# A change to a kernel

A Trainium2 kernel in raw Bass. Each change is traced through the code before it is run; then its result is given, and at the end why.

## The inputs

From the reference program:

~~~python
D_MODEL = 1024
BATCH = 1
SEQ = 512
DEPTH = 1
HG_HEADS = 4
HG_KDIM = 128
HG_VDIM = 128
HG_WIDTH = HG_HEADS * HG_VDIM
HG_FDIM = HG_HEADS * HG_KDIM
HG_CHUNK = 64
ATT_HEADS = 4
ATT_HEAD_DIM = 128
ATT_WIDTH = ATT_HEADS * ATT_HEAD_DIM
IDX_HEADS = 8
IDX_DIM = 64
INDEX_TOPK_MAX = 256
QUERY_BLOCK = 128
D_MIX = HG_WIDTH + ATT_WIDTH
ROPE_THETA = 500000.0
ROPE_FRACTION = 4
D_FF = -(-8 * D_MODEL // (3 * 256)) * 256
N_MOD = 6
EPS = 1e-6
IN_SIZES = (HG_FDIM, HG_FDIM, HG_WIDTH, HG_WIDTH,
            ATT_WIDTH, ATT_WIDTH, ATT_WIDTH,
            IDX_HEADS * IDX_DIM, IDX_DIM, IDX_HEADS)
D_IN = sum(IN_SIZES)
kernel_name = "hymba_hgrn2_dsa_block"
_drawn_inputs = setup_inputs
def setup_inputs(seed: int = 0) -> dict:
    key = jax.random.key(seed)
    ks = jax.random.split(key, 20)
    nrm = lambda k, shape, s: jax.random.normal(k, shape, jnp.float32) * s
    gain = lambda k, shape: 1.0 + 0.02 * jax.random.normal(k, shape, jnp.float32)
    x = nrm(ks[0], (BATCH, SEQ, D_MODEL), 1.0)
    c = nrm(ks[1], (BATCH, D_MODEL), 1.0)
    positions = (jnp.arange(SEQ, dtype=jnp.int32)[None, :]
                 + jax.random.randint(ks[2], (BATCH, 1), 0, 4096, dtype=jnp.int32))
    return {
        "x": x,
        "c": c,
        "positions": positions,
        "w_ada": nrm(ks[3], (DEPTH, D_MODEL, N_MOD * D_MODEL), 0.5 * D_MODEL ** -0.5),
        "b_ada": nrm(ks[4], (DEPTH, N_MOD * D_MODEL), 0.01),
        "norm_pre_mix": gain(ks[5], (DEPTH, D_MODEL)),
        "norm_post_mix": gain(ks[6], (DEPTH, D_MODEL)),
        "norm_pre_ffn": gain(ks[7], (DEPTH, D_MODEL)),
        "norm_post_ffn": gain(ks[8], (DEPTH, D_MODEL)),
        "w_in": nrm(ks[9], (DEPTH, D_MODEL, D_IN), D_MODEL ** -0.5),
        "hgrn_lower_bound": nrm(ks[10], (DEPTH + 1, HG_FDIM), 1.0),
        "hgrn_out_norm": gain(ks[11], (DEPTH, HG_WIDTH)),
        "idx_k_norm_w": gain(ks[12], (DEPTH, IDX_DIM)),
        "idx_k_norm_b": nrm(ks[13], (DEPTH, IDX_DIM), 0.02),
        "w_out": nrm(ks[14], (DEPTH, D_MIX, D_MODEL), D_MIX ** -0.5),
        "w_ffn_in": nrm(ks[15], (DEPTH, D_MODEL, 2 * D_FF), D_MODEL ** -0.5),
        "w_ffn_out": nrm(ks[16], (DEPTH, D_FF, D_MODEL), D_FF ** -0.5),
    }
def setup_inputs(seed=0):
    import zlib
    import numpy as np
    out = dict(_drawn_inputs(seed))
    spreads = {}
    factors = {'b_ada': 3.092,
     'norm_pre_mix': 4.832,
     'norm_post_mix': 8.0,
     'norm_pre_ffn': 22.583,
     'norm_post_ffn': 35.699,
     'hgrn_out_norm': 8.0,
     'idx_k_norm_w': 8.0,
     'idx_k_norm_b': 8.0}
    for name, (base, spread) in spreads.items():
        noise = np.random.default_rng([zlib.crc32(name.encode()), seed]).standard_normal(out[name].shape)
        drawn = base * np.exp(spread * noise) if base else spread * noise
        out[name] = __import__('jax').numpy.asarray(drawn.astype(out[name].dtype))
    for name, factor in factors.items():
        out[name] = (out[name] * factor).astype(out[name].dtype)
    return out
~~~

## The kernel

This version passes the check below. Parts that the changes do not touch are left out, as marked.

~~~python
from contextlib import ExitStack
import numpy as np
import concourse.bass as bass
from concourse import mybir
P = 128
D_MODEL = 1024
SEQ = 512
HG_HEADS = 4
ATT_HEADS = 4
HEAD = 128
IDX_HEADS = 8
IDX_DIM = 64
# ... lines 13 to 21 left out
IK_COLS = IDX_DIM + IDX_HEADS
# ... lines 23 to 29 left out
IDX_COLS = IDX_HEADS * IDX_DIM + IK_COLS
# ... lines 31 to 38 left out
def build(nc, x, c, positions, w_ada, b_ada, norm_pre_mix, norm_post_mix, norm_pre_ffn, norm_post_ffn, w_in,
# ... lines 40 to 44 left out
    with ctx:
        def sb(name, cols, dt=f32, parts=P):
            return ctx.enter_context(nc.sbuf_tensor(name, [parts, cols], dt))
        def sem(name):
            return ctx.enter_context(nc.semaphore(name))
# ... lines 50 to 55 left out
        res = sb("res", 5376)
# ... lines 57 to 65 left out
        ident = sb("ident", P)
        ones = sb("ones", P)
        dup = sb("dup", P)
        swap_idx = sb("swap_idx", P)
        prm_rows = sb("prm_rows", P)
        c_rows = sb("c_rows", P, parts=KT)
        prm = sb("prm", N_PRM)
        rc = sb("rc", 4)
        knorm = sb("knorm", 2)
        mod = sb("mod", 48)
        scale_mix, scale_ffn = sb("scale_mix", KT), sb("scale_ffn", KT)
        silu_k = sb("silu_k", 1)
        hg_par = sb("hg_par", 3 * HG_HEADS)
        hp, hp_out = sb("hp", 2), sb("hp_out", 1)
        lb_diff = sb("lb_diff", HG_HEADS)
        eps = sb("eps", 1)
        w_tok = sb("w_tok", IDX_HEADS * TT)
        ss, rstd = sb("ss", 16), sb("rstd", 8)
        top8 = sb("top8", 24)
        mx, nmx, rs, ri = sb("mx", TT), sb("nmx", TT), sb("rs", TT), sb("ri", TT)
        def part(t, at, n=SEQ):
            return t[:, at:at + n]
        f_, q_sig, q_raw, g_sig, g_raw, q_f, k_b, tot, i_t, i_tok, o_sq, o_rstd, o_n = (
            part(act, n * SEQ) for n in range(13))
        att_hg = act[:, 13 * SEQ:13 * SEQ + 2560]
        at_diag = att_hg.rearrange("p (c x) -> p c x", x=SEQ + P)[:, :, 0:P]
        xn = part(act, 0, TT * D_MODEL)
        xt = part(mix, 0, KT * SEQ)
        junk_x = part(res, 4096, 1024)
        h32 = [part(act, n) for n in (4096, 4608, 9728, 10752)]
        junk = part(act, 5120, 1024)
        y_tmp = [part(act, 4096), part(act, 4608)]
        sum_gate_mix, sum_gate_ffn = part(act, 10240, D_MODEL), part(res, 4096, D_MODEL)
        sum_shift, sum_scale = part(rope, D_MODEL, D_MODEL), part(rope, 0, D_MODEL)
        ang = [part(score, 0), part(score, SEQ), part(bias, P), part(bias, P + SEQ)]
# ... lines 101 to 107 stand in the diff
        blk = part(res, 5120, P)
        pt = part(res, 0, 2048)
        aq, ak, av, av_tok = part(res, 2048), part(res, 2560), part(res, 3072), part(res, 3584)
        p_off = [4096, 4224, 4480, 4864]
        probs = [part(res, p_off[t], P * (t + 1)) for t in range(TT)]
        gate_mix = part(score, 0, 1024)
        s_off = [None, 0, 256, 640]
        b_off = [0, 128, 384, 768]
        sc_t = [None] + [part(score, s_off[t], P * (t + 1)) for t in range(1, TT)]
        bias_t = [part(bias, b_off[t], P * (t + 1)) for t in range(TT)]
        cos_h, sin_h, cos_i, sin_i = (part(rope, n * SEQ) for n in range(4))
        sum_slot = [part(adaw, 0, 2048), part(act, 6656, 2048)]
        tail_slot = part(adaw, D_MODEL, D_MODEL)
        silu_g = [part(adaw, 0), part(adaw, SEQ)]
        start_slot = [part(adaw, 0, 2048), part(act, 4096, 2048), part(act, 6144, 2048), part(act, 8192, 2048),
                      part(act, 0, 2048), part(act, 2048, 2048), part(adaw, 0, 2048), part(act, 4096, 2048)]
        ps = [ctx.enter_context(nc.psum_tensor(f"ps{b}", [P, SEQ], f32)) for b in range(8)]
        const_step, consts = sem("const_step"), sem("consts")
        c_loaded, c_mm, masks_ok = sem("c_loaded"), sem("c_mm"), sem("masks_ok")
        prm_loaded, pos_loaded = sem("prm_loaded"), sem("pos_loaded")
        x_loaded = [sem(f"x_loaded{t}") for t in range(TT)]
        start_loaded = [sem(f"start_loaded{n}") for n in range(START_ADA)]
        x_again = sem("x_again")
        prm_mm, prm_ok, silu_ok, lbd_ok, lb_ok = (sem(n) for n in ("prm_mm", "prm_ok", "silu_ok", "lbd_ok", "lb_ok"))
        small = sem("small")
        sum_loaded, sum_used = [sem(f"sum_loaded{n}") for n in range(2)], sem("sum_used")
        mix_zero, ffn_zero, mix_bias, ffn_bias = (sem(n) for n in ("mix_zero", "ffn_zero", "mix_bias", "ffn_bias"))
        post_loaded, tail_loaded, tail_k = sem("post_loaded"), sem("tail_loaded"), sem("tail_k")
        ada_used, mod_ok, scale_ok = sem("ada_used"), sem("mod_ok"), sem("scale_ok")
        start_rows, start_cols, start_mod, start_scale = (sem(n) for n in (
            "start_rows", "start_cols", "start_mod", "start_scale"))
        ada_sum = sem("ada_sum")
        w_loaded = [sem(f"w_loaded{s}") for s in range(4)]
        hi_ok, lo_ok, group_done = sem("hi_ok"), sem("lo_ok"), sem("group_done")
        idx_done, idx_raw = sem("idx_done"), sem("idx_raw")
        ang_step, sin_ok = sem("ang_step"), sem("sin_ok")
        ss_ok, ln_ok, rstd_ok, xn_ok = sem("ss_ok"), sem("ln_ok"), sem("rstd_ok"), sem("xn_ok")
        xt_mm, h32_even, h32_odd, hhi_ok, hlo_ok = (sem(n) for n in (
# ... lines 146 to 151 stand in the diff
            "ikn_step", "ikn_ok", "ikd_mm", "ik_ok", "wt_mm", "wt_ok"))
        sc_mm, sc_relu, sc_acc, causal_ok = sem("sc_mm"), sem("sc_relu"), sem("sc_acc"), sem("causal_ok")
        top_max, top_rep, bias_ok = sem("top_max"), sem("top_rep"), sem("bias_ok")
        f_sig, f_ok, hp_ok, q_ok, i_raw, iv_mm, iv_ok, g_ok = (sem(n) for n in (
            "f_sig", "f_ok", "hp_ok", "q_ok", "i_raw", "iv_mm", "iv_ok", "g_ok"))
        outer_out, blk_out, at_zero = sem("outer_out"), sem("blk_out"), sem("at_zero")
        lvl_ready, lvl_mm, lvl_out, tot_ok = sem("lvl_ready"), sem("lvl_mm"), sem("lvl_out"), sem("tot_ok")
        o_mm, osq_ok, oss_mm, oln_ok, ors_ok, on_ok, hg_out = (sem(n) for n in (
            "o_mm", "osq_ok", "oss_mm", "oln_ok", "ors_ok", "on_ok", "hg_out"))
        a_raw, a_swap, a_t, a_rope, v_mm, v_ok = (sem(n) for n in ("a_raw", "a_swap", "a_t", "a_rope", "v_mm", "v_ok"))
        lg_mm, lg_ok, nm_ok, exp_ok, ri_ok, p_ok, pt_mm, pt_ok, pv_mm, att_out = (sem(n) for n in (
            "lg_mm", "lg_ok", "nm_ok", "exp_ok", "ri_ok", "p_ok", "pt_mm", "pt_ok", "pv_mm", "att_out"))
        raw_taken, tile_done, yb_ok = sem("raw_taken"), sem("tile_done"), sem("yb_ok")
        gate_mm, gate_ok = sem("gate_mm"), sem("gate_ok")
        xs_hi, xs_ok = sem("xs_hi"), sem("xs_ok")
        ysq_ok, yln_ok, yrs_ok, yt_ok, res_ok = (sem(n) for n in ("ysq_ok", "yln_ok", "yrs_ok", "yt_ok", "res_ok"))
        h_free = sem("h_free")
        silu_done, act_ok = [sem(f"silu_done{v}") for v in range(2)], [sem(f"act_ok{v}") for v in range(2)]
        stored = sem("stored")
        sp_waits, ve_waits, te_waits = sem("sp_waits"), sem("ve_waits"), sem("te_waits")
        block = ctx.enter_context(nc.Block())
        @block.sync
        def _(sp):
            def wait_apart(s, value):
                sp.wait_ge(s, value)
                sp.sem_inc(sp_waits, 1)
            sp.dma_start(c_rows[:, :], c.rearrange("o (n p) -> (o n) p", p=P)).then_inc(c_loaded, 16)
            for t in range(TT):
                sp.dma_start(xr[:, t * D_MODEL:(t + 1) * D_MODEL], x[0, t * P:(t + 1) * P, :]).then_inc(x_loaded[t], 16)
            def load_start_ada(n):
                pair, half = n // 2, n % 2
                slot = start_slot[n].rearrange("p (k n) -> p k n", k=4)
                for a, col in enumerate((0, D_MODEL)):
                    sp.dma_start(slot[:, :, a * 2 * P:(a + 1) * 2 * P],
                                 w_ada[0].rearrange("(k p) n -> p k n", p=P)[
                                     :, 4 * half:4 * half + 4, col + pair * 2 * P:col + (pair + 1) * 2 * P]
# ... lines 188 to 196 left out
            for at, src, count in rows:
                sp.dma_start(prm_rows[at:at + count, :],
                             src.rearrange("o (n p) -> (o n) p", p=P)).then_inc(prm_loaded, 16)
# ... lines 200 to 204 left out
            sp.dma_start(knorm[0:IDX_DIM, 0:1], idx_k_norm_w.rearrange("o p -> p o")).then_inc(pos_loaded, 16)
            sp.dma_start(knorm[0:IDX_DIM, 1:2], idx_k_norm_b.rearrange("o p -> p o")).then_inc(pos_loaded, 16)
# ... lines 207 to 218 left out
                sp.wait_ge(ada_used, n - 5)
                load_start_ada(n)
            for k in (6, 7):
                sp.wait_ge(lo_ok, k - 3)
                load_idx(k)
            def load_cols(src, col, n, slot):
                sp.dma_start(w_raw[slot][:, 0:KT * n].rearrange("p (k n) -> p k n", k=KT),
                             src[0].rearrange("(k p) n -> p k n", p=P)[:, :, ds(col, n)]).then_inc(w_loaded[slot], 16)
            def load_rows(src, k, slot):
                sp.dma_start(w_raw[slot][:, :], src[0][ds(k * P, P), :]).then_inc(w_loaded[slot], 16)
            hg_cols = (COL_F, COL_Q, COL_I, COL_G)
            def load_hg(h, j):
                wait_apart(lo_ok, h * 4 + (G_HG - 3 + j))
                load_cols(w_in, h * P + hg_cols[j], P, j)
            def load_att(h, j):
                wait_apart(lo_ok, h * 3 + (G_ATT - 2 + j))
                load_cols(w_in, h * P + (COL_AQ, COL_AK, COL_AV)[j], P, j)
            def load_out(k):
                sp.wait_ge(lo_ok, G_OUT - 2 + min(k, 2) if k < 4 else G_OUT - 3 + k)
                load_rows(w_out, k, k % 4)
            w_ada_k = w_ada[0].rearrange("(k p) n -> p k n", p=P)
            def load_sum(n):
                col = (2, 3, 4)[n // 4] * D_MODEL
                if n == 0:
                    sp.wait_ge(ada_used, START_ADA)
                elif n == 1:
                    sp.wait_ge(o_mm, HG_HEADS)
                else:
                    sp.wait_ge(sum_used, 2 * n - 2)
                sp.dma_start(sum_slot[n % 2].rearrange("p (k n) -> p k n", k=2),
                             w_ada_k[:, 2 * (n % 4):2 * (n % 4) + 2, col:col + D_MODEL]).then_inc(sum_loaded[n % 2], 16)
            def load_tail(k):
                wait_apart(sum_used, k + SUMS)
                sp.dma_start(tail_slot, w_ada[0][ds(k * P, P), 5 * D_MODEL:6 * D_MODEL]).then_inc(tail_loaded, 16)
            for j in range(4):
# ... lines 254 to 259 stand in the diff
                load_hg(s + 2, 0)
                load_hg(s + 2, 1)
            load_hg(3, 2)
            load_hg(3, 3)
            load_sum(0)
            sp.wait_ge(mix_zero, 1)
            sp.dma_start(sum_gate_mix[0:1, :], b_ada[0:1, 2 * D_MODEL:3 * D_MODEL]).then_inc(mix_bias, 16)
            load_att(0, 0)
            load_att(0, 1)
            load_att(0, 2)
            for j in range(3):
                load_att(1, j)
            load_sum(1)
            load_att(2, 0)
            load_att(2, 1)
            load_sum(2)
            load_att(2, 2)
            load_sum(3)
            load_att(3, 0)
            sp.wait_ge(bias_ok, TT - 1)
            sp.dma_start(gate_mix, norm_post_mix.broadcast_to([P, D_MODEL])).then_inc(post_loaded, 16)
            sp.dma_start(gate_ffn[:, :], norm_post_ffn.broadcast_to([P, D_MODEL])).then_inc(post_loaded, 16)
            load_att(3, 1)
            load_sum(4)
            load_att(3, 2)
            load_sum(5)
            load_sum(6)
            load_out(0)
            load_out(1)
            load_sum(7)
            load_out(2)
            load_out(3)
            load_sum(8)
            for k in range(4, KT):
                load_out(k)
            load_sum(9)
# ... lines 296 to 302 left out
            def load_fin(i):
                for u, (tile, half) in enumerate(((0, 0), (0, 1), (1, 0), (1, 1))):
                    wait_apart(lo_ok, i * 4 + (G_FIN - 3 + u))
                    load_cols(w_ffn_in, i * 256 + (half * D_FF + tile * P), P, u)
# ... lines 307 to 323 left out
        def _(pool):
# ... lines 325 to 329 left out
            step(pool.memset(ones[:, :], 1.0))
            step(pool.memset(eps[:, :], EPS))
            step(pool.affine_select(out=ident[:, :], in_=ones[:, :], compare_op=ALU.is_equal, fill=0.0, base=0,
                                    pattern=[[-1, P]], channel_multiplier=1))
            step(pool.memset(silu_pad[:, :], 0.0))
            for half in range(2):
                step(pool.tensor_copy(dup[0:IDX_DIM, half * IDX_DIM:(half + 1) * IDX_DIM],
                                      ident[0:IDX_DIM, 0:IDX_DIM]))
            step(pool.memset(swap_idx[:, :], 0.0))
            for lo in range(2):
                v = swap_idx[:, :].rearrange("p (b n) -> p b n", b=2)[:, :, 8 * lo:8 * lo + 8]
                step(pool.affine_select(out=v, in_=v, compare_op=ALU.not_equal, fill=1.0, base=0 if lo else -8,
                                        pattern=[[-IDX_DIM, 2], [-1, 8]], channel_multiplier=1))
            step(pool.memset(bias_t[0], 0.0))
            step(pool.affine_select(out=bias_t[0], in_=bias_t[0], compare_op=ALU.is_ge, fill=NEG, base=0,
                                    pattern=[[-1, P]], channel_multiplier=1))
            pool.memset(top8[:, :], 0.0).then_inc(consts, 1)
            def level_mask(n):
                h, nb = 1 << n, P >> (n + 1)
                m = masks[:, n * P:(n + 1) * P]
                v = m.rearrange("p (b two h) -> p b two h", b=nb, two=2)
                step(pool.memset(m, 1.0))
                step(pool.memset(v[:, :, 0, :], 0.0))
                step(pool.affine_select(out=m, in_=m, compare_op=ALU.is_ge, fill=0.0, base=0,
                                        pattern=[[-2 * h, nb], [0, 2 * h]], channel_multiplier=1))
                step(pool.affine_select(out=m, in_=m, compare_op=ALU.is_ge, fill=0.0, base=h - 1,
                                        pattern=[[2 * h, nb], [0, 2 * h]], channel_multiplier=-1))
            for m in range(5):
                level_mask(m)
            for j in range(4):
                rows = slice(32 * j, 32 * j + 32)
                step(pool.tensor_copy(block_masks[rows, 0:32], ident[rows, rows]))
                step(pool.tensor_copy(block_masks[rows, 32:192].rearrange("p (m c) -> p m c", m=5),
                                      masks[rows, :].rearrange("p (m c) -> p m c", m=5)[:, :, rows]))
            pool.sem_inc(masks_ok, 1)
# ... lines 365 to 370 stand in the diff
            pool.memset(sum_gate_ffn, 0.0).then_inc(ffn_zero, 1)
        @block.scalar
        def _(sc):
            def split_hi(slot, use, free, n=1024):
                sc.wait_ge(w_loaded[slot], use * 16 + 16)
                if free is not None:
                    sc.wait_ge(group_done, free)
                sc.activation(w_hi[slot][:, 0:n], w_raw[slot][:, 0:n], ACT.Copy).then_inc(hi_ok, 1)
            sc.wait_ge(c_mm, 1)
            sc.wait_ge(const_step, 4)
            sc.activation(silu_pad[:, :].rearrange("p (k m) -> p k m", k=KT)[:, :, 0], ps[6][:, 0:KT],
                          ACT.Silu).then_inc(silu_ok, 1)
            def row_stats(seen, t):
                n = TT * seen + t
                if seen:
                    sc.wait_ge(res_ok, 2 * (t + 1))
                    sc.wait_ge(ysq_ok, 2 * min(t + 2, TT))
                else:
                    sc.wait_ge(x_loaded[t], 16)
                if n:
                    sc.wait_ge(ss_ok, n)
                sc.activation(junk if seen else junk_x, xr[:, t * D_MODEL:(t + 1) * D_MODEL], ACT.Square,
                              accum_out=ss[:, t:t + 1]).then_inc(ss_ok, 1)
                sc.wait_ge(ss_ok, n + 1)
                sc.activation(rstd[:, t:t + 1], ss[:, t:t + 1], ACT.Ln, scale=1.0 / D_MODEL,
                              bias=eps[:, :]).then_inc(ln_ok, 1)
                sc.wait_ge(ln_ok, n + 1)
                sc.activation(rstd[:, t:t + 1], rstd[:, t:t + 1], ACT.Exp, scale=-0.5).then_inc(rstd_ok, 1)
            def norm_hi(shift_at, scale_cols):
                for k in range(0, KT, 2):
                    n = KT + k
                    sc.wait_ge(xt_mm, n + 2)
                    if k >= 4:
                        sc.wait_ge(hlo_ok, n - 2)
                    sc.activation(h32[(k + 1) % 4], ps[k + 1][:, :], ACT.Identity, scale=scale_cols[:, k + 1:k + 2],
# ... lines 406 to 435 left out
            def sines(kind):
                for n in (2 * kind, 2 * kind + 1):
                    sc.wait_ge(ang_step, (25, 27, 12, 14)[n])
                    sc.activation((cos_h, sin_h, cos_i, sin_i)[n], ang[n], ACT.Sin).then_inc(sin_ok, 1)
# ... lines 440 to 453 left out
            for at, n in enumerate(IDX_ORDER):
# ... lines 455 to 457 left out
                else:
                    sc.wait_ge(idx_done, at + 1)
                sc.activation(ikw[0:rows, :] if n == 4 else iq[:, n * SEQ:(n + 1) * SEQ], ps[n][0:rows, :],
                              ACT.Copy).then_inc(idx_raw, 1)
            split_hi(2, U_HG[2], G_HG - 1)
            sc.wait_ge(wt_mm, 1)
            sc.activation(w_tok[:, :], ps[4][:, 0:IDX_HEADS * TT], ACT.Copy,
                          scale=float(IDX_HEADS ** -0.5 * IDX_DIM ** -0.5)).then_inc(wt_ok, 1)
            sc.wait_ge(ikc_ok, 1)
            sc.activation(relu[0][0:IDX_DIM, :], r_tmp[0:IDX_DIM, :], ACT.Square).then_inc(iksq_ok, 1)
            sc.wait_ge(ikv_mm, 1)
            sc.activation(relu[1][0:IDX_DIM, :], ps[7][0:IDX_DIM, :], ACT.Ln, scale=1.0 / IDX_DIM,
                          bias=eps[0:IDX_DIM, :]).then_inc(ikln, 1)
            sc.wait_ge(ikln, 1)
            sc.activation(relu[1][0:IDX_DIM, :], relu[1][0:IDX_DIM, :], ACT.Exp, scale=-0.5).then_inc(ikr_ok, 1)
# ... lines 473 to 495 left out
            def level_32(h):
# ... lines 497 to 502 left out
                for j in range(4):
                    rows = slice(32 * j, 32 * j + 32)
# ... lines 505 to 517 left out
            def att_raw(h, js=(0, 1, 2)):
                for j, dst in ((j, (aq, ak, av)[j]) for j in js):
                    sc.wait_ge(group_done, h * 3 + (G_ATT + j + 1))
                    sc.activation(dst, ps[(1, 0, 1)[j]][:, :], ACT.Copy).then_inc(a_raw, 1)
# ... lines 522 to 552 left out
            def score_relu(n):
# ... lines 554 to 557 left out
                sc.activation(relu[n % 4][:, 0:P * (t + 1)], ps[2 + n % 4][:, 0:P * (t + 1)],
# ... lines 559 to 573 left out
            def split_x_hi(k):
                tile_k = slice(k * SEQ, (k + 1) * SEQ)
# ... lines 576 to 663 left out
        def _(ve):
# ... lines 665 to 672 left out
            def split_x_lo(k):
                ve.wait_ge(xs_hi, k + 1)
                part_k = slice(k * SEQ, (k + 1) * SEQ)
# ... lines 676 to 768 left out
            def start_mods(pair):
                ve.wait_ge(start_cols, pair + 1)
                two = slice(2 * pair, 2 * pair + 2)
# ... lines 772 to 776 left out
                V.scalar_tensor_tensor(out=scale_mix[:, two], in0=mod[:, 8 + 2 * pair:10 + 2 * pair], scalar=1.0,
                                       in1=prm[:, C_PRE_MIX + 2 * pair:C_PRE_MIX + 2 * pair + 2], op0=ALU.add,
                                       op1=ALU.mult).then_inc(start_scale, 1)
                ve.wait_ge(start_scale, pair + 1)
            def feature_in(k):
                xk = xt[:, k * SEQ:(k + 1) * SEQ]
                V.tensor_scalar(xk, xk, scale_mix[:, k:k + 1], mod[:, k:k + 1], ALU.mult, ALU.add).then_inc(h32_ok, 1)
            def feature_lo(k):
                ve.wait_ge(hhi_ok, k + 1)
                V.tensor_tensor(h_lo[:, k * SEQ:(k + 1) * SEQ], xt[:, k * SEQ:(k + 1) * SEQ],
                                h_hi[:, k * SEQ:(k + 1) * SEQ].bitcast(f32), ALU.subtract).then_inc(hlo_ok, 1)
            for pair in range(4):
                start_mods(pair)
                feature_in(2 * pair)
                feature_in(2 * pair + 1)
                feature_lo(2 * pair)
                split_lo(2 * pair + 1, (2 * pair + 1) % 4, IDX_COLS)
                feature_lo(2 * pair + 1)
                if pair == 0:
                    ve.wait_ge(pos_loaded, 64)
                    astep(V.tensor_copy(pos, pos_i[:, :].bitcast(i32)))
                    angles(1, False)
                elif pair == 1:
                    angles(0, False)
                if pair == 0:
                    angles(1, True)
                elif pair == 1:
                    angles(0, True)
                if pair < 3:
                    split_lo(2 * pair + 2, (2 * pair + 2) % 4, IDX_COLS)
            split_lo(G_HG, 0)
            split_lo(G_HG + 1, 1)
            ve.wait_ge(sin_ok, 4)
            def rotate(dst, partner, cos, sin, n, t1, t2):
                V.tensor_tensor(t1, dst, cos, ALU.mult)
                V.tensor_tensor(t2, partner, sin, ALU.mult).then_inc(idx_t, 1)
# ... lines 813 to 829 stand in the diff
            ve.wait_ge(ikn_step, 1)
# ... lines 831 to 844 stand in the diff
                    ve.wait_ge(sc_relu, n + 1)
                    w = w_tok[:, t * IDX_HEADS + h:t * IDX_HEADS + h + 1]
                    r = relu[n % 4][:, 0:P * (t + 1)]
                    if h == 0:
                        V.tensor_scalar(sc_t[t], r, w, None, ALU.mult).then_inc(sc_acc, 1)
                    else:
                        ve.wait_ge(sc_acc, n)
                        V.scalar_tensor_tensor(out=sc_t[t], in0=r, scalar=w, in1=sc_t[t], op0=ALU.mult,
                                               op1=ALU.add).then_inc(sc_acc, 1)
                    n += 1
                    if n == 12:
                        split_lo(G_HG + 3, 3)
                ve.wait_ge(sc_acc, n)
                V.tensor_tensor(sc_t[t][:, t * P:(t + 1) * P], sc_t[t][:, t * P:(t + 1) * P], bias_t[0],
                                ALU.add).then_inc(causal_ok, 1)
            ve.wait_ge(causal_ok, TT - 1)
            split_lo(G_HG + 4, 0)
            ve.wait_ge(lb_ok, 1)
            V.tensor_scalar(hpv[:, :, 0], hpv[:, :, 1], -1.0, 1.0, ALU.mult, ALU.add).then_inc(small, 1)
            ve.wait_ge(small, 1)
            ve.wait_ge(masks_ok, 1)
            def head_tail(h):
                V.tensor_copy(hp_out[:, :], hg_par[:, ds(h * 3 + 2, 1)]).then_inc(hp_ok, 1)
                ve.wait_ge(ors_ok, h + 1)
                V.tensor_tensor(o_n, ps[7][:, :], o_rstd, ALU.mult).then_inc(on_ok, 1)
                ve.wait_ge(on_ok, h + 1)
                ve.wait_ge(hp_ok, h * 2 + (2 if isinstance(h, int) and h == HG_HEADS - 1 else 3))
                V.scalar_tensor_tensor(out=mix[:, ds(h * SEQ, SEQ)], in0=o_n, scalar=hp_out[:, :], in1=g_w,
                                       op0=ALU.mult, op1=ALU.mult).then_inc(hg_out, 1)
                ve.wait_ge(hg_out, h + 1)
            def hg_body(h):
                def find_eight(n):
                    t = n % 3 + 1
                    if not (isinstance(h, int) and h == 0 and n < 3):
                        wait_apart(top_rep, h * 12 + (n - 2))
                    V.max(top8[:, 8 * (t - 1):8 * t], sc_t[t]).then_inc(top_max, 1)
# ... lines 881 to 895 left out
                src = f_w
                for st in range(LEVELS):
                    half = 0 if st == 0 else 1 << (st - 1)
# ... lines 899 to 901 left out
                    elif st < LEVELS - 1:
                        nb = SEQ // (2 * half)
                        qv = q_f.rearrange("p (b two h) -> p b two h", two=2, h=half)
                        kv = k_b.rearrange("p (b two h) -> p b two h", two=2, h=half)
                        tv = src.rearrange("p (b two) -> p b two", two=2)
                        if st > 1:
                            ve.wait_ge(tot_ok, h * 8 + (st - 1))
                        V.tensor_tensor(qv[:, :, 1, :], qv[:, :, 1, :],
                                        tv[:, :, 0:1].to_broadcast([P, nb, half]), ALU.mult)
                        V.tensor_tensor(kv[:, :, 0, :], kv[:, :, 0, :],
                                        tv[:, :, 1:2].to_broadcast([P, nb, half]), ALU.mult).then_inc(lvl_ready, 1)
                        nxt = tot[:, t_off:t_off + nb]
                        V.tensor_tensor(nxt, tv[:, :, 0], tv[:, :, 1], ALU.mult).then_inc(tot_ok, 1)
                        src, t_off = nxt, t_off + nb
# ... lines 916 to 938 left out
                    elif st in (0, 2, 5, 9):
                        at, slot = {0: (5, 1), 2: (6, 2), 5: (7, 3), 9: (8, 0)}[st]
                        split_lo(h * 4 + (G_HG + at), slot)
# ... lines 942 to 945 left out
            def att_rotate(h):
                rot = slice(0, 32)
                for n, dst in enumerate((aq, ak)):
# ... lines 949 to 951 left out
                    V.stream_shuffle(tot[rot, :], dst[rot, :], PARTNER_HEAD).then_inc(a_swap, 1)
                    V.tensor_tensor(f_w[rot, :], dst[rot, :], cos_h[rot, :], ALU.mult)
# ... lines 954 to 956 left out
                    V.tensor_tensor(dst[rot, :], f_w[rot, :], tot[rot, :], ALU.add).then_inc(a_rope, 1)
# ... lines 958 to 1074 left out
            def split_act(k, slot):
                at = slice(slot * SEQ, (slot + 1) * SEQ)
# ... lines 1077 to 1080 left out
                V.tensor_copy(h_hi[:, at], act[:, ds(k * SEQ, SEQ)]).then_inc(xs_hi, 1)
                ve.wait_ge(xs_hi, k + (KT + 1))
                V.tensor_tensor(h_lo[:, at], act[:, ds(k * SEQ, SEQ)], h_hi[:, at].bitcast(f32),
# ... lines 1084 to 1114 left out
        def _(te):
            mm = nc.tensor.matmul
            def feature_step(k, slot, bank, rows=P, freeing=False):
# ... lines 1118 to 1120 left out
                for n, (a, b) in enumerate(((wh, hh), (wh, hl), (wl, hh))):
                    last = mm(ps[bank][0:rows, :], a, b, start=(k == 0 and n == 0), stop=(k == KT - 1 and n == 2))
# ... lines 1123 to 1132 left out
            def row_tile(slot, x_slot, t, first=False, last_one=False):
                at = x_slot * SEQ + t * P
                xh, xl = h_hi[:, at:at + P], h_lo[:, at:at + P]
                for b in range(2):
                    wh, wl = (w[slot][:, b * SEQ:(b + 1) * SEQ] for w in (w_hi, w_lo))
                    for n, (a, w) in enumerate(((xh, wh), (xh, wl), (xl, wh))):
                        last = mm(ps[2 * t + b][:, :], a, w, start=(first and n == 0), stop=(last_one and n == 2))
# ... lines 1140 to 1160 left out
            def ada_mm(bank, strip, k, w, first, last_one):
                return mm(ps[bank][strip * 32:(strip + 1) * 32, :], silu_pad[:, k * 32:(k + 1) * 32], w, start=first,
                          stop=last_one)
            def ada_half(bank, half, w):
                for strip in range(4):
                    last = ada_mm(bank, strip, 4 * half + strip, w[:, strip * ADA_COLS:(strip + 1) * ADA_COLS],
                                  half == 0, half == 1)
# ... lines 1168 to 1171 left out
            for t in range(TT):
# ... lines 1173 to 1175 left out
                for half in range(2):
                    if t == 3 and half:
                        te.wait_ge(xt_high, 1)
                    for k in range(4):
                        at = t * D_MODEL + (4 * half + k) * P
                        last = nc.tensor.transpose(ps[2 * (t % 3) + half][:, k * P:(k + 1) * P], xn[:, at:at + P],
# ... lines 1182 to 1184 left out
            def start_ada(pair):
                if pair:
                    te.wait_ge(start_rows, pair)
                for half in range(2):
                    te.wait_ge(start_loaded[2 * pair + half], 32)
                    ada_half(7, half, start_slot[2 * pair + half])
            def start_sums(pair):
# ... lines 1192 to 1194 left out
                for q in range(4):
                    last = mm(ps[6][:, q:q + 1], ada_rows[:, q * P:(q + 1) * P], ones[:, 0:1], start=True, stop=True)
                last.then_inc(start_cols, 1)
            def idx_high(k, groups):
                slot = k % 4
                hh = h_hi[:, k * SEQ:(k + 1) * SEQ]
                for n in groups:
                    if n == IDX_ORDER[0]:
                        te.wait_ge(lo_ok, k + 1)
                        te.wait_ge(hhi_ok, k + 1)
                    rows = IK_COLS if n == 4 else P
                    for i, w in enumerate((w_hi, w_lo)):
                        mm(ps[n][0:rows, :], w[slot][:, n * P:n * P + rows], hh, start=(k == 0 and i == 0), stop=False)
            def idx_low(k):
                slot = k % 4
                te.wait_ge(hlo_ok, k + 1)
                for n in IDX_ORDER:
                    rows = IK_COLS if n == 4 else P
                    last = mm(ps[n][0:rows, :], w_hi[slot][:, n * P:n * P + rows], h_lo[:, k * SEQ:(k + 1) * SEQ],
                              start=False, stop=(k == KT - 1))
                    if n == IDX_ORDER[-1]:
                        last.then_inc(group_done, 1)
                    elif k == KT - 1:
                        last.then_inc(idx_done, 1)
            start_ada(0)
            te.wait_ge(prm_loaded, 16 * 5)
            nc.tensor.transpose(ps[6][:, KT:KT + N_PRM], prm_rows[0:N_PRM, :],
                                ident[0:N_PRM, 0:N_PRM]).then_inc(prm_mm, 1)
            te.wait_ge(prm_ok, 1)
            start_sums(0)
            idx_high(0, IDX_ORDER)
            idx_low(0)
            for pair in range(1, 4):
                start_ada(pair)
                idx_high(2 * pair - 1, IDX_ORDER[:2])
                start_sums(pair)
                idx_high(2 * pair - 1, IDX_ORDER[2:])
                idx_low(2 * pair - 1)
                idx_high(2 * pair, IDX_ORDER)
# ... lines 1234 to 1245 stand in the diff
                        te.wait_ge(lo_ok, hh * 4 + (G_HG + j + 1))
                        if j >= 2:
                            te.wait_ge((f_sig, q_ok)[j - 2], hh + 1)
                        elif isinstance(hh, int) and hh == 0:
                            te.wait_ge(idx_raw, 3 - j)
                        else:
                            te.wait_ge((i_raw, g_ok)[j], hh)
                    feature_step(k, j, 1 - j % 2)
            def att_project(h, start, end):
                for j, k in ((s // KT, s % KT) for s in range(start, end)):
                    if k == 0:
                        te.wait_ge(lo_ok, h * 3 + (G_ATT + j + 1))
                        if isinstance(h, int) and h == 0:
                            te.wait_ge((i_raw, g_ok, a_raw)[j], (HG_HEADS, HG_HEADS, 1)[j])
                        elif j != 1:
                            te.wait_ge(a_raw, h * 3 + j // 2)
                    feature_step(k, j, 1 - j % 2)
            def gate_rows(total, bank, b):
                mm(ps[bank][:, :], ones[:, :], total[:, b * SEQ:(b + 1) * SEQ], start=True,
                   stop=True).then_inc(gate_mm, 1)
            def ffn_sums():
                for n in range(2 * KT):
                    total = (sum_shift, sum_scale)[n // KT]
                    last = mm(ps[3][:, n:n + 1], total[:, n % KT * P:(n % KT + 1) * P], ones[:, 0:1], start=True,
                              stop=True)
                last.then_inc(ada_sum, 1)
            kd = slice(0, IDX_DIM)
            te.wait_ge(idx_raw, 1)
            for t in range(TT):
                last = mm(ps[4][:, t * IDX_HEADS:(t + 1) * IDX_HEADS], ikw[IDX_DIM:IK_COLS, t * P:(t + 1) * P],
# ... lines 1276 to 1302 stand in the diff
                score_mm(n)
                score_mm(n + 1)
                hg_project(0, 12 + n // 2, 13 + n // 2)
            hg_project(0, 24, 32)
            te.wait_ge(sc_relu, 24)
            def hg_body(h, last_head):
                def level(st):
                    te.wait_ge(lvl_ready, h * LEVELS + (st + 1))
                    if 2 <= st < 8:
                        te.wait_ge(lvl_out, h * 6 + (st - 1))
                    elif st >= 8:
                        te.wait_ge(outer_out, h * 4 + (st - 7))
                    bank = ps[2 + st % 2]
                    if st < 7:
                        ahead = 32 if st == 6 else 0
                        for t in range(TT):
                            for j in (0, 2) if st == 6 else range(4):
                                at = t * P + 32 * j
                                last = mm(bank[32 * j:32 * j + 32, t * 32:(t + 1) * 32], k_b[:, at:at + 32],
                                          q_f[:, at + ahead:at + ahead + 32], start=True, stop=True)
                    elif st == 7:
                        for t in range(TT):
                            last = mm(bank[0:64, t * 64:(t + 1) * 64], k_b[:, t * P:t * P + 64],
                                      q_f[:, t * P + 64:(t + 1) * P], start=True, stop=True)
                    elif st == 8:
                        for b in range(2):
                            last = mm(bank[:, b * P:(b + 1) * P], k_b[:, 2 * b * P:(2 * b + 1) * P],
                                      q_f[:, (2 * b + 1) * P:(2 * b + 2) * P], start=True, stop=True)
                    else:
                        for b in range(2):
                            last = mm(bank[:, b * 2 * P:(b + 1) * 2 * P], k_b[:, b * P:(b + 1) * P],
                                      q_f[:, 2 * P:4 * P], start=True, stop=True)
                    last.then_inc(lvl_mm, 1)
                def project(n):
                    if last_head:
                        att_project(0, n * 24 // 32, (n + 3 if n < 27 else n + 2) * 24 // 32)
                    else:
                        hg_project(h + 1, n, n + 3 if n < 27 else n + 2)
# ... lines 1341 to 1356 left out
                for s in range(TT):
                    last = mm(ps[7][:, s * P:SEQ], i_tok[:, s * P:(s + 1) * P],
# ... lines 1359 to 1362 left out
                else:
                    hg_project(h + 1, 31, 32)
                te.wait_ge(osq_ok, h + 1)
                mm(ps[4][:, :], ones[:, :], o_sq, start=True, stop=True).then_inc(oss_mm, 1)
# ... lines 1367 to 1369 left out
            def logits(h, t, bank):
                if t >= 2:
                    te.wait_ge(lg_ok, h * 4 + (t - 1))
                mm(ps[bank][:, 0:P * (t + 1)], aq[:, t * P:(t + 1) * P], ak[:, 0:P * (t + 1)], start=True,
# ... lines 1374 to 1386 left out
            def values(h, t, bank):
                te.wait_ge(pt_ok, h * 4 + (t + 1))
                for s in range(t + 1):
                    last_mm = mm(ps[bank][:, t * P:(t + 1) * P], av_tok[:, s * P:(s + 1) * P],
# ... lines 1391 to 1518 left out
def rope_constants():
    rc = np.zeros((P, 4), np.float32)
    rc[:, 1] = rc[:, 3] = 1.0
    for at, dim in ((0, HEAD), (2, IDX_DIM)):
        half = dim // 8
        freq = (np.float32(ROPE_THETA) ** (-np.arange(half, dtype=np.float32) / np.float32(half))).astype(np.float32)
        for start in range(0, P, dim):
            for j in range(half):
                rc[start + j, at:at + 2] = freq[j], -1.0
                rc[start + half + j, at:at + 2] = freq[j], 1.0
# ... lines 1529 to 1543 left out
~~~

## The check

Each version is built for the chip and then run in the instruction-level simulator with its race detector on. The run must end, and the outputs must be finite and agree with the reference within bounds. A version can fail by a data race, a semaphore race, a deadlock, NaN or inf, wrong values, a read of memory that it has not written, or a refusal by the build. The simulator fills memory that was never written with NaN and refuses most reads of bytes that still belong to an earlier tile.

## Change 1, to the kernel above

~~~diff
--- before.py
+++ after.py
@@ -101,7 +101,7 @@
         pos_i, pos, turn_fix = part(gate_ffn, 0), part(gate_ffn, SEQ), part(act, 10240)
         f_w, g_w = part(act, 9216), part(act, 9728)
         xr = part(res, 0, TT * D_MODEL)
-        iq = part(res, 0, 2048)
+        iq, iq_part = part(res, 0, 2048), part(act, 4096, 2048)
         ik, ikw, r_tmp = part(res, 2048), part(res, 2560), part(res, 3072)
         r_tmp2 = part(res, 4608)
         relu = [part(res, 3584), part(res, 4096), r_tmp, r_tmp2]
@@ -146,6 +146,7 @@
             "xt_mm", "h32_even", "h32_odd", "hhi_ok", "hlo_ok"))
         xt_low, xt_high, h32_ok = sem("xt_low"), sem("xt_high"), sem("h32_ok")
         idx_swap, idx_t, idx_ok = sem("idx_swap"), sem("idx_t"), sem("idx_ok")
+        part_zero, part_ok = sem("part_zero"), [sem(f"part_ok{n}") for n in range(2)]
         ikm_mm, ikc_ok, iksq_ok, ikv_mm, ikln, ikr_ok = (sem(n) for n in (
             "ikm_mm", "ikc_ok", "iksq_ok", "ikv_mm", "ikln", "ikr_ok"))
         ikn_step, ikn_ok, ikd_mm, ik_ok, wt_mm, wt_ok = (sem(n) for n in (
@@ -254,6 +255,13 @@
                 load_hg(0, j)
             load_hg(1, 0)
             load_hg(1, 1)
+            sp.wait_ge(part_zero, 1)
+            for half in range(2):
+                cols = slice(half * 2 * SEQ, (half + 1) * 2 * SEQ)
+                sp.wait_ge(idx_raw, 3 + 2 * half)
+                for at in (0, IDX_DIM):
+                    for dst, src in ((at, at + 8), (at + 8, at)):
+                        sp.dma_start(iq_part[dst:dst + 8, cols], iq[src:src + 8, cols]).then_inc(part_ok[half], 16)
             with sp.Fori(0, 2) as s:
                 load_hg(s + 1, 2)
                 load_hg(s + 1, 3)
@@ -365,6 +373,7 @@
             pool.wait_ge(sin_ok, 4)
             pool.memset(sum_gate_mix, 0.0).then_inc(mix_zero, 1)
             pool.wait_ge(ada_used, START_ADA)
+            pool.memset(iq_part, 0.0).then_inc(part_zero, 1)
             pool.wait_ge(sin_ok, 4)
             pool.memset(at_diag, 0.0).then_inc(at_zero, 1)
             pool.wait_ge(att_out, ATT_HEADS)
@@ -813,17 +822,18 @@
                 ve.wait_ge(idx_t, n + 1)
                 V.tensor_tensor(dst, t1, t2, ALU.add).then_inc(idx_ok, 1)
             def rotate_iq(n, at):
-                ve.wait_ge(idx_swap, at + 1)
+                tile_n = slice(n * SEQ, (n + 1) * SEQ)
+                ve.wait_ge(idx_raw, n + 2)
+                ve.wait_ge(part_ok[n // 2], 64)
                 if at:
                     ve.wait_ge(idx_ok, at)
-                rotate(iq[:, n * SEQ:(n + 1) * SEQ], ps[6 - n % 2][:, :], cos_i, sin_i, at, o_n, r_tmp2)
+                rotate(iq[:, tile_n], iq_part[:, tile_n], cos_i, sin_i, at, o_n, r_tmp2)
             kd = slice(0, IDX_DIM)
             ve.wait_ge(ikm_mm, 1)
             ve.wait_ge(idx_raw, 1)
             V.scalar_tensor_tensor(out=r_tmp[kd, :], in0=ps[7][kd, :], scalar=-1.0 / IDX_DIM, in1=ikw[kd, :],
                                    op0=ALU.mult, op1=ALU.add).then_inc(ikc_ok, 1)
             rotate_iq(0, 0)
-            rotate_iq(1, 1)
             ve.wait_ge(ikr_ok, 1)
             ve.wait_ge(ikc_ok, 1)
             V.tensor_tensor(r_tmp[kd, :], r_tmp[kd, :], relu[1][kd, :], ALU.mult).then_inc(ikn_step, 1)
@@ -831,14 +841,14 @@
             V.tensor_scalar(r_tmp[kd, :], r_tmp[kd, :], knorm[kd, 0:1], knorm[kd, 1:2], ALU.mult,
                             ALU.add).then_inc(ikn_ok, 1)
             split_lo(G_HG + 2, 2)
-            ve.wait_ge(idx_swap, 3)
+            ve.wait_ge(idx_swap, 1)
             ve.wait_ge(ikn_ok, 1)
-            ve.wait_ge(idx_ok, 2)
-            rotate(r_tmp[kd, :], ps[7][kd, :], cos_i[kd, :], sin_i[kd, :], 2, r_tmp2[kd, :], relu[0][kd, :])
+            ve.wait_ge(idx_ok, 1)
+            rotate(r_tmp[kd, :], ps[7][kd, :], cos_i[kd, :], sin_i[kd, :], 1, r_tmp2[kd, :], relu[0][kd, :])
+            rotate_iq(1, 2)
             rotate_iq(2, 3)
             rotate_iq(3, 4)
             ve.wait_ge(wt_ok, 1)
-            ve.wait_ge(idx_ok, 5)
             n = 0
             for t in range(1, TT):
                 for h in range(IDX_HEADS):
@@ -1234,12 +1244,6 @@
                 idx_low(2 * pair)
             idx_high(KT - 1, IDX_ORDER)
             idx_low(KT - 1)
-            def idx_partner(n, at):
-                te.wait_ge(idx_raw, n + 2)
-                if n >= 2:
-                    te.wait_ge(idx_ok, n - 1)
-                mm(ps[6 - n % 2][:, :], swap_idx[:, :], iq[:, n * SEQ:(n + 1) * SEQ], start=True,
-                   stop=True).then_inc(idx_swap, 1)
             def hg_project(hh, start, end):
                 for j, k in ((s // KT, s % KT) for s in range(start, end)):
                     if k == 0:
@@ -1276,27 +1280,25 @@
                           ident[IDX_DIM:IK_COLS, IDX_DIM:IK_COLS], start=True, stop=True)
             last.then_inc(wt_mm, 1)
             mm(ps[7][kd, :], ones[kd, kd], ikw[kd, :], start=True, stop=True).then_inc(ikm_mm, 1)
-            idx_partner(0, 0)
-            idx_partner(1, 1)
             te.wait_ge(iksq_ok, 1)
             te.wait_ge(ikc_ok, 1)
             mm(ps[7][kd, :], ones[kd, kd], relu[0][kd, :], start=True, stop=True).then_inc(ikv_mm, 1)
             hg_project(0, 0, 5)
             te.wait_ge(ikn_ok, 1)
             mm(ps[7][kd, :], swap_idx[kd, kd], r_tmp[kd, :], start=True, stop=True).then_inc(idx_swap, 1)
-            idx_partner(2, 3)
-            idx_partner(3, 4)
-            te.wait_ge(idx_ok, 3)
+            hg_project(0, 5, 8)
+            te.wait_ge(idx_ok, 2)
             mm(ps[7][:, :], dup[kd, :], r_tmp[kd, :], start=True, stop=True).then_inc(ikd_mm, 1)
-            hg_project(0, 5, 12)
+            hg_project(0, 8, 12)
             te.wait_ge(ik_ok, 1)
-            te.wait_ge(idx_ok, 5)
             te.wait_ge(wt_ok, 1)
             def score_mm(n):
                 t, h = n // IDX_HEADS + 1, n % IDX_HEADS
                 rows = slice(IDX_DIM * (h % 2), IDX_DIM * (h % 2) + IDX_DIM)
                 if n >= 4:
                     te.wait_ge(sc_relu, n - 3)
+                if n < 8 and n % 2 == 0:
+                    te.wait_ge(idx_ok, (1, 3, 4, 5)[n // 2])
                 mm(ps[2 + n % 4][:, 0:P * (t + 1)], iq[rows, (h // 2) * SEQ + t * P:(h // 2) * SEQ + (t + 1) * P],
                    ik[rows, 0:P * (t + 1)], start=True, stop=True).then_inc(sc_mm, 1)
             for n in range(0, 24, 2):
~~~

### Trace

1. The diff, hunk by hunk.
 - Names: `iq_part` is act columns 4096..6143.
 - Semaphores: `part_zero` and `part_ok[0..1]` are added.
 - SP: eight SBUF-to-SBUF DMAs of 8 rows by 1024 columns from `iq` to `iq_part`, behind `part_zero` and `idx_raw` 3 and 5.
 - Pool: a memset of `iq_part` after `ada_used`.
 - Vector: `rotate_iq` reads `iq_part` instead of ps[6]/ps[5]; the key rotation becomes number 1, and query tiles 1..3 become rotations 2..4; the wait for `idx_ok` 5 before the scores goes.
 - Tensor: `idx_partner` and its waits go; `hg_project(0, 5, 12)` is split; the single `idx_ok` 5 wait becomes `(1, 3, 4, 5)[n // 2]` inside `score_mm`.

2. Who else owns act 4096..6143? `start_slot[1]` and `start_slot[7]` cover it exactly; `i_t`, `i_tok`, `o_sq` and `o_rstd` are the four later tenants. The memset follows `pool.wait_ge(ada_used, START_ADA)`, the same threshold that lets `load_sum(0)` reuse slot 0, so the start loads have been consumed. `xn` ends at column 4095. `i_t` is filled from head 0, j = 2, which ends at project step 23, issued with n = 22; by then Tensor has waited for `idx_ok` 5 at n = 6. The new buffer is free in that window.

3. Are the swapped rows right? The matrix `swap_idx` took column 64b+j from row 64b+8+j, and column 64b+8+j from row 64b+j. The DMAs give `iq_part[at:at+8]` from `iq[at+8:at+16]` and the reverse, for `at` 0 and 64. Every other row is zero in both forms, and the memset writes those rows before SP starts the DMAs through `part_zero`. Values agree.

4. Do the DMA counts work? Half 0 has four transfers, each adding 16, so `part_ok[0]` ends at 64; half 1 does the same on its own semaphore. The Trainium skill's DMA page says only the full increment means that all data landed, and each wait is for the full total of 64. SP waits for `idx_raw` 3 (ikw, tile 0, tile 1) before half 0 and 5 before half 1. `rotate_iq(0)` overwrites tile 0 only after all half-0 reads finished. No transfer races with a rotation.

5. Can SP reach the DMAs? Ahead of them, `load_hg(1, 1)` needs `lo_ok` = 4 + G_HG - 3 + 1 = G_HG + 2. Vector gives that with `split_lo(G_HG + 1, 1)`, before `rotate_iq(0, 0)`. `part_zero` needs the masks, `sin_ok` 4 and `ada_used` 8, none of which depends on a rotation. After the DMAs, `load_hg(1, 2)` needs G_HG + 3, which Vector reaches later without SP's help. No cycle shows in the printed lines.

6. The rotation numbers. `idx_ok` runs: tile 0 gives 1, key gives 2, tiles 1, 2, 3 give 3, 4, 5. `rotate(..., n, ...)` waits `idx_t` n + 1, and the calls use n = 0, 1, 2, 3, 4 in order. The key's `idx_swap` wait is 1 and one increment remains. Tensor's `te.wait_ge(idx_ok, 2)` precedes the `dup` product, which reads the rotated key and overwrites ps[7] after Vector read it. Counts close.

7. Waits lost with `idx_partner`: `idx_raw` 4 and 5, which ordered ScalarE's copies out of ps[2] and ps[3] before `score_mm(0)` and `score_mm(1)` write them. Does another wait cover them? Tensor still waits `wt_ok` 1, incremented by the `w_tok` activation, which ScalarE issues after the copy loop. The PSUM page calls ScalarE's queue strict FIFO, so those reads are over. That closes.

8. `score_mm` against `iq`: n = 0,1 use tile 0 with `idx_ok` 1; n = 2,3 use tile 1 with 3; n = 4,5 tile 2 with 4; n = 6,7 tile 3 with 5. From n = 8 everything is rotated. Each operand read is guarded.

9. What else did the old blanket wait for `idx_ok` 5 protect? Scratch. `relu = [part(res, 3584), part(res, 4096), r_tmp, r_tmp2]`, so `relu[3]` is `r_tmp2`, res 4608..5119. Each query rotation ends with `o_n, r_tmp2`, hence writes `r_tmp2` with `partner * sin` and reads it in the add. ScalarE's score activation writes `relu[n % 4][:, 0:P * (t + 1)]`; for n = 3, t = 1, that is columns 4608..4863 of res.

10. Is ScalarE's n = 3 write held until rotations 3 and 4 (tiles 2 and 3) finish? `score_mm(2)` waits `idx_ok` 3, and `score_mm(3)` has an odd n and no wait of its own beyond that. At `idx_ok` 3 Vector has finished tile 1 and goes straight to `rotate_iq(2, 3)`, whose waits are `idx_raw` 4, `part_ok[1]` 64 and `idx_ok` 3. It then writes and reads `r_tmp2`, as does `rotate_iq(3, 4)`. Nothing in Tensor's path to `score_mm(3)` depends on either. A wait for `sc_acc` cannot serve n = 3: Vector's first `sc_acc` increment follows all rotations, but a four-buffer ring needs it only from n = 4. The lines at the head of `score_relu` are left out; the diff does not touch them, and the unchanged kernel needed no rotation wait there, since Tensor had waited for `idx_ok` 5 before the first score.

11. The other ring buffers: `relu[0]` was the key rotation's scratch, finished at `idx_ok` 2; `relu[1]` was read before `ikn_step`; `r_tmp` was read by the `dup` product before `ik_ok`. Only `relu[3]` overlaps with live rotations. Vector's removed wait for `idx_ok` 5 matters little, as its score work follows its own rotations and waits `sc_relu`.

12. Weighing: the DMA path, counts, banks and order all hold. The loosened score wait lets ScalarE write `relu[3]` (n = 3) while Vector uses the same bytes as `r_tmp2` for tiles 2 and 3. The pair is unordered on any schedule by the printed lines, so a race detector should report it before any wrong value is compared. The forecast is a data race.

Verdict before the run: it fails with a data race (chance of passing: 7 in 100).

### Result

The version failed with a data race.

~~~text
RaceCondition: Single-core race (core 0)
WRITE(res) without proper synchronization with prior op READ(res) which is DVE instruction #91, but this WRITE is only synchronized with DVE instructions through #85.
Prior Instruction I-1501 : DVE TensorTensor wait:S[idx_t]>=5 out=[dt.float32@res_set+1536:[[5376, 128], [1, 512]]] in=[dt.float32@act_set+6144:[[11264, 128], [1, 512]], dt.float32@res_set+4608:[[5376, 128], [1, 512]]] op=AluOpType.add  update:S[idx_ok]++1
Current Instruction I-684 : ACT Activation wait:S[sc_mm]>=4 out=[dt.float32@res_set+4608:[[5376, 128], [1, 256]]] in=[dt.float32@ps5_set:[[512, 128], [1, 256]], 0, 1, 0] func=ActivationFunctionType.Relu  update:S[sc_relu]++1
~~~

## Trying a fix

Steps 9 and 10 found it: `I-684` (`sc_mm` 4, so n = 3) writes `relu[3]` at res 4608 while `I-1501`, the add of the last rotation, reads those bytes as `r_tmp2`. The repair must hold n = 3 until `idx_ok` is 5.

~~~diff
--- before.py
+++ after.py
@@ -1298,6 +1298,6 @@
                 if n >= 4:
                     te.wait_ge(sc_relu, n - 3)
-                if n < 8 and n % 2 == 0:
-                    te.wait_ge(idx_ok, (1, 3, 4, 5)[n // 2])
+                if n < 4:
+                    te.wait_ge(idx_ok, (1, 1, 3, 5)[n])
                 mm(ps[2 + n % 4][:, 0:P * (t + 1)], iq[rows, (h // 2) * SEQ + t * P:(h // 2) * SEQ + (t + 1) * P],
                    ik[rows, 0:P * (t + 1)], start=True, stop=True).then_inc(sc_mm, 1)
~~~

`score_mm(3)` now follows all five rotations, so the ScalarE write behind `sc_mm` 4 does too. Products 0 to 2 still start early, and tiles 2 and 3 stay guarded, since n = 4 and later follow n = 3 in Tensor's order. The rotations need nothing from the score products, so no cycle arises. The remaining risk is a second fault around `iq_part` or the DMAs that the first one hid. Chance of passing: 85 in 100.

The patched version passed the check.

The run confirms that the wait on `score_mm(3)` removes the race and that no second fault shows in the simulator; the patched version was not run on a chip. The patch cures the fault. It gives up overlap of products 3 to 5 with the late rotations. "The repair must hold n = 3" is too strong: the rotations could instead use scratch apart from `relu[3]`.

## Why change 1 failed

Bytes with two names need an order from the last reader under one name to the first writer under the other. In the passing kernel Tensor's `te.wait_ge(idx_ok, 5)` before the scores gave it.

Without it the code leaves the pair unordered, and the Trainium skill's architecture overview states that engines meet only through semaphores and that unsynchronised access is a real hazard. A chip could take relu values into tile 2 or tile 3 of `iq`; not run.

The trace in hindsight. The trace's forecast was right. Step 10 decided it, with step 9 giving the exact buffer, columns and n. Two steps have false words. Step 2 calls `i_t`, `i_tok`, `o_sq` and `o_rstd` "the four later tenants", but `h32[0]`, `h32[1]`, `junk` and `y_tmp` also lie on those columns; the race is in `res`, so this does not touch the forecast. Step 5 says Vector reaches G_HG + 3 "without SP's help", yet `rotate_iq(0, 0)` stands before `split_lo(G_HG + 2, 2)` and waits `part_ok[0]` 64, which SP's DMAs raise. No cycle follows, since those DMAs precede `load_hg(1, 2)`.

Step 4's "ikw, tile 0, tile 1" rests on the left-out `IDX_ORDER`, though `idx_raw, n + 2` supports it. Steps 10 and 11 rest partly on left-out `score_relu` and `ik_ok` lines. The message settles the first: no hidden wait in `score_relu` covers the pair. The pass of the patched version bears out step 11's other buffers in the simulator.

To carry over. When one wait for a final count is split into waits per operand, list every buffer that the old wait also protected, under each alias, and check that the first new writer is still ordered after the last earlier access.
